# A change to a kernel

A Trainium2 kernel in raw Bass. Each change is traced through the code before it is run; then its result is given, and at the end why.

## The inputs

From the reference program:

~~~python
D_MODEL = 1024
BATCH = 1
SEQ = 256
DEPTH = 2
HEAD_DIM = 64
N_HEADS_A = 8
N_HEADS_B = 8
MOBA_BLOCK = 256
MOBA_TOPK = 3
MOBA_QCHUNK = 32
DILATED_PAIRS = ((128, 1), (512, 4), (2048, 16))
BAND_BLOCK = 128
ROPE_THETA = 10000.0
GDN_QK_HEADS = 8
GDN_V_HEADS = 16
GDN_HEAD_DIM = 128
GDN_CONV = 4
GDN_CHUNK = 64
N_EXPERTS = 32
N_GROUPS = 4
EXPERTS_PER_GROUP = N_EXPERTS // N_GROUPS
TOP_K = 2
D_FF_EXPERT = 512
MOE_BLOCK = 256
LN_EPS = 1e-5
NORM_EPS = 1e-6
NEG = -1e30
N_EVEN = (DEPTH + 1) // 2
N_ODD = DEPTH // 2
AB_HEADS = N_HEADS_A + N_HEADS_B
AB_IN = 3 * AB_HEADS * HEAD_DIM
AB_OUT = AB_HEADS * HEAD_DIM
GDN_QK = GDN_QK_HEADS * GDN_HEAD_DIM
GDN_V = GDN_V_HEADS * GDN_HEAD_DIM
GDN_CONV_CH = 2 * GDN_QK + GDN_V
GDN_IN = GDN_CONV_CH + GDN_V + 2 * GDN_V_HEADS
DEEPNORM_ALPHA = (2.0 * DEPTH) ** 0.25
DEEPNORM_BETA = (8.0 * DEPTH) ** -0.25
kernel_name = "moba_dilated_gdn_grouped_moe_deepnorm"
f32 = jnp.float32
_drawn_inputs = setup_inputs
def setup_inputs(seed: int = 0) -> dict:
    key = jax.random.key(seed)
    ks = jax.random.split(key, 20)
    def nrm(k, shape, scale):
        return jax.random.normal(k, shape, f32) * scale
    beta = DEEPNORM_BETA
    dt = jnp.exp(jax.random.uniform(ks[6], (N_ODD, GDN_V_HEADS), f32, math.log(1e-3), math.log(1e-1)))
    return {
        "x": nrm(ks[0], (BATCH, SEQ, D_MODEL), 1.0),
        "ab_w_in": nrm(ks[1], (N_EVEN, D_MODEL, AB_IN), D_MODEL ** -0.5),
        "ab_w_out": nrm(ks[2], (N_EVEN, AB_OUT, D_MODEL), beta * AB_OUT ** -0.5),
        "gdn_w_in": nrm(ks[3], (N_ODD, D_MODEL, GDN_IN), D_MODEL ** -0.5),
        "gdn_conv_w": nrm(ks[4], (N_ODD, GDN_CONV, GDN_CONV_CH), GDN_CONV ** -0.5),
        "gdn_a_log": jnp.log(jax.random.uniform(ks[5], (N_ODD, GDN_V_HEADS), f32, 1.0, 16.0)),
        "gdn_dt_bias": dt + jnp.log(-jnp.expm1(-dt)),
        "gdn_norm_g": 1.0 + nrm(ks[7], (N_ODD, GDN_HEAD_DIM), 0.02),
        "gdn_w_out": nrm(ks[8], (N_ODD, GDN_V, D_MODEL), beta * GDN_V ** -0.5),
        "mix_ln_g": 1.0 + nrm(ks[9], (DEPTH, D_MODEL), 0.02),
        "mix_ln_b": nrm(ks[10], (DEPTH, D_MODEL), 0.02),
        "router_w": nrm(ks[11], (D_MODEL, N_EXPERTS), D_MODEL ** -0.5),
        "router_bias": nrm(ks[12], (N_EXPERTS,), 0.01),
        "moe_w1": nrm(ks[13], (DEPTH, N_EXPERTS, D_MODEL, D_FF_EXPERT), D_MODEL ** -0.5),
        "moe_w3": nrm(ks[14], (DEPTH, N_EXPERTS, D_MODEL, D_FF_EXPERT), D_MODEL ** -0.5),
        "moe_w2": nrm(ks[15], (DEPTH, N_EXPERTS, D_FF_EXPERT, D_MODEL), beta * D_FF_EXPERT ** -0.5),
        "ffn_ln_g": 1.0 + nrm(ks[16], (DEPTH, D_MODEL), 0.02),
        "ffn_ln_b": nrm(ks[17], (DEPTH, D_MODEL), 0.02),
    }
def setup_inputs(seed=0):
    import zlib
    import numpy as np
    out = dict(_drawn_inputs(seed))
    spreads = {}
    factors = {'gdn_norm_g': 8.0}
    for name, (base, spread) in spreads.items():
        noise = np.random.default_rng([zlib.crc32(name.encode()), seed]).standard_normal(out[name].shape)
        drawn = base * np.exp(spread * noise) if base else spread * noise
        out[name] = __import__('jax').numpy.asarray(drawn.astype(out[name].dtype))
    for name, factor in factors.items():
        out[name] = (out[name] * factor).astype(out[name].dtype)
    return out
~~~

## The kernel

This version passes the check below. Parts that the changes do not touch are left out, as marked.

~~~python
from contextlib import ExitStack
import numpy as np
import concourse.bass as bass
from concourse import mybir
F32 = mybir.dt.float32
BF16 = mybir.dt.bfloat16
I32 = mybir.dt.int32
U32 = mybir.dt.uint32
U8 = mybir.dt.uint8
ALU = mybir.AluOpType
ACT = mybir.ActivationFunctionType
AX = mybir.AxisListType.X
P = 128
D = 1024
SEQ = 256
NT = SEQ // P
DJ = D // P
HALF = 512
ALPHA = (2.0 * 2) ** 0.25
# ... lines 20 to 25 left out
GH = 8
C = 64
NC_ = SEQ // C
GD = 128
GDN_SCALE = GD ** -0.5
NORM_EPS = 1e-6
# ... lines 32 to 37 stand in the diff
EG = NE // NG
FF = 512
CAP = 64
PASSES = SEQ // CAP
NIT = PASSES * NE
# ... lines 43 to 51 left out
for _n, _w in (("ident", P), ("ones", P), ("upper", P), ("mask_a", 384), ("mask_b", 384), ("cos", 64), ("sin", 64),
               ("iota", CAP), ("decay_mask", P)):
# ... lines 54 to 56 left out
def tables():
# ... lines 58 to 62 left out
    put("ident", p == np.arange(P)[None])
# ... lines 64 to 83 left out
class Own:
    def __init__(self, eng, sem):
        self.eng, self.sem, self.n, self.loop = eng, sem, 0, None
    def __call__(self, ins):
        ins.then_inc(self.sem, 1)
        self.n += 1
    def wait(self):
        self.eng.wait_ge(self.sem, self.n if self.loop is None else self.loop + self.n)
    def link(self, ins):
        self(ins)
        self.wait()
def build(nc, a, out):
    with ExitStack() as ctx:
# ... lines 97 to 104 left out
        arena = sb("arena", [P, 72 * 256])
# ... lines 106 to 113 left out
        mv = sb("mv", [P, NT, 2])
        spread = sb("spread", [P, NT, 3])
        eps = sb("eps", [P, 1])
        psum = [ctx.enter_context(nc.psum_tensor(f"bank{i}", [P, HALF], F32)) for i in range(8)]
        def k(name):
            at, w = COLS[name]
            return const[:, at:at + w]
        ident = k("ident")
        def area(kb, shape, dt=F32, size=4):
            n = int(np.prod(shape)) * size // 4
            at = int(kb * 256)
            v = arena[:, at:at + n]
            if dt != F32:
                v = v.bitcast(dt)
            if len(shape) == 1:
                return v
            names = "abcde"[:len(shape)]
            sizes = {n_: s for n_, s in zip(names[1:], shape[1:])}
            return v.rearrange(f"p ({' '.join(names)}) -> p {' '.join(names)}", **sizes)
        lnp = area(48, [2, D])
# ... lines 134 to 179 left out
        gq = area(0, [2, GH, SEQ])
        vtok = area(16, [NC_, GH, GD])
        ktok = area(32, [NC_, 4, GD])
        nlt = area(32, [4, NC_, P])
        tri = area(40, [4, NC_, P])
        ty = area(48, [4, NC_, P])
        triT = area(56, [4, NC_, P])
        att = area(64, [4, NC_, P])
        xc = area(32, [2, 2, TAPS - 1 + SEQ])
        cv = area(37, [2, 2, SEQ])
        ce = area(41, [2, 2, SEQ])
        vT = area(45, [2, NC_, 2, C])
        rn = area(49, [2, 2, SEQ])
        sq = area(64, [2, 2, SEQ])
        gT = area(53, [5, SEQ])
        state = y[:, 0, :].rearrange("p (h d) -> p h d", h=8)
        vnew = area(40, [2, GD])
        vdec = area(41, [2, GD])
        rres = area(42, [2, GD])
        oq = area(43, [2, GD])
        goT = area(0, [2 * GH, SEQ])
        zt = area(40, [4, HALF])
        gcol = sb("gcol", [P, 8, NC_ * GH])
        sdec = sb("sdec", [P, GH, NC_, 2])
# ... lines 204 to 208 left out
        gcT = sb("gcT", [16, SEQ])
        flag = sb("flag", [P, 2, 2], I32)
        const_in, small_in, x_in, ln_in, gdn_in, out_done = (sem(n) for n in ("const_in", "small_in", "x_in", "ln_in", "gdn_in", "out_done"))
        slot_full = [sem(f"slot_full{i}") for i in range(RING)]
        init = sem("init")
        own_act, own_dve = sem("own_act"), sem("own_dve")
        x_ready = sem("x_ready")
        xT_ps, xT_sb = sem("xT_ps"), sem("xT_sb")
        y_sb, var_sb, rstd_sb = sem("y_sb"), sem("var_sb"), sem("rstd_sb")
# ... lines 218 to 224 left out
        cw_ps, cw_sb = sem("cw_ps"), sem("cw_sb")
        ba_ps, ba_exp, ba_ab, ba_sp, gc_sb, col_ps, col_sb, col_exp = (
            sem(n) for n in ("ba_ps", "ba_exp", "ba_ab", "ba_sp", "gc_sb", "col_ps", "col_sb", "col_exp"))
        cv_ps, xc_sb, cv_sb, ce_sb, si_sb, sq_sb, ss_ps, qk_sb, vt_ps, vt_sb = (
            sem(n) for n in ("cv_ps", "xc_sb", "cv_sb", "ce_sb", "si_sb", "sq_sb", "ss_ps", "qk_sb", "vt_ps", "vt_sb"))
        row_ps, dm_sb, dt_sb, kk_ps, kk_sb = (sem(n) for n in ("row_ps", "dm_sb", "dt_sb", "kk_ps", "kk_sb"))
        ly_ps, ly_sb, tl_ps, tri_sb, tt_ps, tt_sb = (
            sem(n) for n in ("ly_ps", "ly_sb", "tl_ps", "tri_sb", "tt_ps", "tt_sb"))
        kt_ps, kt_sb, ks_ps, r_sb, oq_sb, tr2_ps, vn_sb, vd_sb, ao_ps, ao_sb, su_ps, st_sb = (
            sem(n) for n in ("kt_ps", "kt_sb", "ks_ps", "r_sb", "oq_sb", "tr2_ps", "vn_sb", "vd_sb", "ao_ps", "ao_sb",
                             "su_ps", "st_sb"))
        tri_init, dec_exp = sem("tri_init"), sem("dec_exp")
        ss_sb, rms_sb = sem("ss_sb"), sem("rms_sb")
# ... lines 238 to 278 left out
        def _(sp):
# ... lines 280 to 332 left out
            sp.dma_start(const[:], a["const"]).then_inc(const_in, 16)
# ... lines 334 to 348 left out
            for t in range(NT):
                sp.wait_ge(x_ready, 7 + t)
# ... lines 351 to 353 left out
        def _(pool):
            def load_ln(n, g, b):
                pool.dma_start(lnp[:, 0], g.partition_broadcast(P)).then_inc(ln_in, 16)
                pool.dma_start(lnp[:, 1], b.partition_broadcast(P)).then_inc(ln_in, 16)
            def parts(layer):
                for t in range(NT):
                    pool.wait_ge(part_act, 4 * layer + t + 1)
                    nc.gpsimd.tensor_tensor(out=res[:, t].rearrange("p (j q) -> p j q", j=DJ),
                                            in0=x[:, t].rearrange("p (q j) -> p j q", j=DJ), in1=xs[:, t, 0],
                                            op=ALU.subtract).then_inc(left_sb, 1)
                for t in range(NT):
                    pool.wait_ge(part_act, 4 * layer + 2 + t + 1)
                    nc.gpsimd.tensor_tensor(out=xs[:, t, 2], in0=res[:, t].rearrange("p (j q) -> p j q", j=DJ),
                                            in1=xs[:, t, 1], op=ALU.subtract).then_inc(xs_sb, 1)
            nc.gpsimd.memset(zeros_b[:], 0.0).then_inc(init, 1)
            nc.gpsimd.memset(flag[:], 0).then_inc(init, 1)
            nc.gpsimd.memset(eps[:], NORM_EPS).then_inc(init, 1)
            load_ln(0, a["mix_ln_g"][0], a["mix_ln_b"][0])
            pool.dma_start(levels_in, a["levels"].rearrange("p (n q) -> p n q", n=LEVELS)).then_inc(small_in, 16)
# ... lines 373 to 375 left out
            pool.wait_ge(x_ready, 2)
            load_ln(1, a["ffn_ln_g"][0], a["ffn_ln_b"][0])
            parts(0)
            pool.wait_ge(x_ready, 4)
            pool.dma_start(cw_in, a["gdn_conv_w"][0].rearrange("w (c p) -> (w c) p", p=P)).then_inc(gdn_in, 16)
            nc.gpsimd.memset(wba, 0.0).then_inc(init, 1)
            pool.wait_ge(init, 4)
            for i, at in enumerate((0, 32)):
                src = a["gdn_w_in"][0][:, QKV_CH + 2048 + 16 * i:QKV_CH + 2048 + 16 * (i + 1)]
                pool.dma_start(wba[:, :, at:at + 16], src.rearrange("(p j) n -> p j n", j=DJ)).then_inc(gdn_in, 16)
            pool.dma_start(ab[32:48, 0:1], a["gdn_dt_bias"].rearrange("o h -> h o")).then_inc(gdn_in, 16)
            pool.dma_start(ab[32:48, 1:2], a["gdn_a_log"].rearrange("o h -> h o")).then_inc(gdn_in, 16)
            for n in range(2):
                nc.gpsimd.memset(xc[:, n, :, 0:TAPS - 1], 0.0).then_inc(init, 1)
            pool.wait_ge(tl_ps, 2 * (LEVELS - 1) * 4)
            load_ln(2, a["mix_ln_g"][1], a["mix_ln_b"][1])
            pool.wait_ge(x_ready, 6)
            load_ln(3, a["ffn_ln_g"][1], a["ffn_ln_b"][1])
            parts(1)
        @block.tensor
        def _(pe):
            mm, transpose = nc.tensor.matmul, nc.tensor.transpose
            zeros_row = zeros_b[:].unsqueeze(1).to_broadcast([P, 4, P])
            def slot_ready(u):
                pe.wait_ge(slot_full[u % RING], 16 * (u // RING + 1))
            def transpose_x(n):
                for t in range(NT):
                    if n:
                        pe.wait_ge(x_ready, 2 * (n - 1) + 1 + t)
                        pe.wait_ge(mix_ps, 4 * n)
                        pe.wait_ge(y_sb, 2 * n)
                    for b in range(4):
                        for jj in range(2):
                            j = 2 * b + jj
                            last = transpose(psum[b][:, jj * SEQ + t * P:jj * SEQ + (t + 1) * P], x[:, t, j::DJ], ident)
                        if t:
                            last.then_inc(xT_ps, 1)
            def attention():
                pe.wait_ge(x_in, 16)
                pe.wait_ge(const_in, 16)
# ... lines 416 to 447 left out
                def scores(h):
                    e, pair, bank = h % 2, h // 2, psum[h % 2]
# ... lines 450 to 462 left out
                def values(h):
# ... lines 464 to 470 left out
                    mm(o[:, P:SEQ], vtk[:, 1, col], pT[:, h % 2, SEQ:3 * P], start=False, stop=True).then_inc(o_ps, 1)
# ... lines 472 to 488 left out
            def router(layer):
# ... lines 490 to 495 left out
                pe.wait_ge(init, 2)
# ... lines 497 to 508 left out
                mm(r[:, 2 * NE:3 * NE], ones_b[:], both_b[:, 1], start=False, stop=True).then_inc(rank_ps, 1)
            def gather(s, b, wait):
                pe.wait_ge(s.pick, wait + s.g)
# ... lines 512 to 520 left out
            def scatter(s, b, wait):
                pe.wait_ge(s.y, wait + s.g)
                pe.wait_ge(s.gpt, wait + s.z)
# ... lines 524 to 565 left out
            def moe(layer, u0):
# ... lines 567 to 575 left out
                for b in (0, 2, 1, 3):
                    mm(psum[b][:], zeros_b[:], zeros_row, start=False, stop=True).then_inc(mix_ps, 1)
            def gdn():
                transpose_x(2)
                pe.wait_ge(gdn_in, 80)
                transpose(psum[7][:, 0:P], cw_in, ident).then_inc(cw_ps, 1)
                pe.wait_ge(xT_sb, 12)
                for j in range(DJ):
                    last = mm(psum[3][0:48, 0:SEQ], wba[:, j], xT[:, j], start=(j == 0), stop=(j == DJ - 1))
                last.then_inc(ba_ps, 1)
                def project(n):
                    if n >= 2:
                        pe.wait_ge(xc_sb, n - 1)
                    for i in range(2):
# ... lines 590 to 593 left out
                        for j in range(DJ):
                            last = mm(psum[n % 2][:, i * SEQ:(i + 1) * SEQ],
# ... lines 596 to 598 left out
                def squares(m):
                    pe.wait_ge(sq_sb, m + 1)
                    if m >= 2:
                        pe.wait_ge(ss_sb, m // 2 * 2)
                    mm(psum[2 + 2 * (m % 2)][:], k("ones"), sq[:, m % 2].rearrange("p a b -> p (a b)"), start=True,
                       stop=True).then_inc(ss_ps, 1)
                def v_tokens(m):
                    h = m - 8
                    pe.wait_ge(si_sb, m + 1)
                    if h >= 2:
                        pe.wait_ge(vt_sb, h - 1)
# ... lines 610 to 618 stand in the diff
                        v_tokens(n - 2)
                    if n == 4:
                        pe.wait_ge(gc_sb, 1)
                        for w in range(2):
                            src = gT[0:16, 2] if w else gcT[:]
                            for c in range(NC_):
                                for e in range(2):
                                    last = mm(psum[3][e * C:(e + 1) * C, (w * NC_ + c) * GH:(w * NC_ + c + 1) * GH],
# ... lines 627 to 647 stand in the diff
                            bank = psum[4 + i % 4]
                            if h - 4 * half >= 2:
                                pe.wait_ge(kk_sb, i - 3)
                            for cc in range(2):
                                c = 2 * g + cc
                                src = gq[:, :, h, c * C:(c + 1) * C].unsqueeze(2).to_broadcast([P, 2, 2, C])
                                for e in range(2):
                                    last = mm(bank[e * C:(e + 1) * C, cc * 2 * P:(cc + 1) * 2 * P],
                                              gq[:, 1, h, c * C:(c + 1) * C], src, start=True, stop=True)
                            last.then_inc(kk_ps, 1)
                    for n in range(4):
                        pe.wait_ge(tri_init, 4 * half + n + 1)
                        for c in range(NC_):
                            last = transpose(psum[n][:, c * P:(c + 1) * P], triT[:, n, c], ident)
                        last.then_inc(tt_ps, 1)
                    for lv in range(1, LEVELS):
                        for n in range(4):
                            g = (half * (LEVELS - 1) + lv - 1) * 4 + n
                            pe.wait_ge(tt_sb, g + 1)
                            for c in range(NC_):
                                last = mm(psum[n][:, c * P:(c + 1) * P], nlt[:, n, c], tri[:, n, c], start=True, stop=True)
                            last.then_inc(ly_ps, 1)
                        for n in range(4):
                            g = (half * (LEVELS - 1) + lv - 1) * 4 + n
                            pe.wait_ge(ly_sb, g + 1)
                            for c in range(NC_):
                                left, right = (ty, triT) if lv == LEVELS - 1 else (triT, ty)
                                last = mm(psum[4 + n][:, c * P:(c + 1) * P], left[:, n, c], right[:, n, c], start=True,
                                          stop=True)
                            last.then_inc(tl_ps, 1)
                        if lv < LEVELS - 1:
                            for n in range(4):
                                g = (half * (LEVELS - 1) + lv - 1) * 4 + n
                                pe.wait_ge(tri_sb, g + 1)
# ... lines 682 to 687 stand in the diff
                                last = mm(psum[n][e * C:(e + 1) * C, c * P:(c + 1) * P],
                                          gq[:, 1, 4 * half + n, c * C:(c + 1) * C], ident, start=True, stop=True)
                        last.then_inc(kt_ps, 1)
                    pe.wait_ge(kt_sb, 4 * half + 4)
                    pe.wait_ge(tri_sb, (half + 1) * (LEVELS - 1) * 4)
                    def read_state(g):
# ... lines 694 to 702 left out
                        bank = psum[g % 2]
                        for w in (1, 0):
                            for e in range(2):
                                last = mm(bank[e * C:(e + 1) * C, w * P:(w + 1) * P], gq[:, w, h, c * C:(c + 1) * C],
                                          state[:, 2 * n + e], start=True, stop=True)
                        last.then_inc(ks_ps, 1)
                    def solve(g):
# ... lines 710 to 716 left out
                        rhs = rres[:, g % 2] if c else vtok[:, 0, 4 * half + n]
                        mm(psum[2 + g % 2][:, 0:P], triT[:, n, c], rhs, start=True, stop=True).then_inc(tr2_ps, 1)
                    def finish(g):
                        c, n = g // 4, g % 4
                        G = half * 16 + g
# ... lines 722 to 727 stand in the diff
                            if g >= 1:
                                pe.wait_ge(st_sb, half * 12 + g)
                            for e in range(2):
                                part = slice(e * C, (e + 1) * C)
                                last = mm(psum[6 + e][:, 0:P], ktok[part, c, n], vdec[part, g % 2], start=True, stop=True)
# ... lines 733 to 740 left out
                for zz in range(4):
# ... lines 742 to 744 left out
                    for cp in range(2):
# ... lines 746 to 748 left out
                        else:
                            pe.wait_ge(ao_sb, 32)
                        for cc in range(2):
                            c = 2 * cp + cc
                            for j in range(DJ):
                                for e in range(2):
                                    last = mm(psum[Z_BANKS[i % 4]][e * C:(e + 1) * C, cc * SEQ:(cc + 1) * SEQ],
                                              xT[:, j, c * C:(c + 1) * C], w[:, j, :, e], start=(j == 0), stop=(j == DJ - 1))
# ... lines 757 to 786 left out
        def _(act):
# ... lines 788 to 791 left out
            def inverse_root(n):
                for t in range(NT):
                    var, r = spread[:, t, 0:1], spread[:, t, 1:2]
                    act.wait_ge(var_sb, 2 * n + t + 1)
                    own.link(do(r, var, ACT.Ln))
                    do(r, r, ACT.Exp, scale=-0.5).then_inc(rstd_sb, 1)
# ... lines 798 to 832 left out
            def moe(layer):
                evacuate_xT(1 + 2 * layer)
                for t in range(NT):
                    act.wait_ge(x_ready, 4 * layer + 1 + t)
# ... lines 837 to 861 left out
            def gdn():
                evacuate_xT(2)
                act.wait_ge(cw_ps, 1)
# ... lines 865 to 871 left out
                for n in range(18):
                    if n < 16:
# ... lines 874 to 876 left out
                        else:
                            act.wait_ge(init, 6)
                        copy(xc[:, n % 2, :, TAPS - 1:], psum[n % 2][:].rearrange("p (i t) -> p i t", i=2)
                             ).then_inc(xc_sb, 1)
# ... lines 881 to 891 left out
                    if 4 <= n < 12 and n % 2 == 0:
# ... lines 893 to 899 left out
                        own.wait()
                        for i in range(2):
                            do(rn[:, i], rn[:, i], ACT.Exp, scale=-0.5).then_inc(ss_sb, 1)
                    if n == 5:
                        act.wait_ge(col_sb, 1)
                        do(gcol[:, 2], gcol[:, 0], ACT.Exp).then_inc(col_exp, 1)
                    if n >= 10:
                        h = n - 10
# ... lines 908 to 922 stand in the diff
                            copy(ty[:, n].rearrange("p c i -> p (c i)"), psum[n][:]).then_inc(ly_sb, 1)
                        for n in range(4 if lv < LEVELS - 1 else 0):
                            act.wait_ge(tt_ps, (half * (LEVELS - 1) + lv) * 4 + n + 1)
                            dst = triT if lv else tri
                            copy(dst[:, n].rearrange("p c i -> p (c i)"), psum[n][:]).then_inc(tt_sb, 1)
# ... lines 928 to 933 stand in the diff
                        u = c * GH + 4 * half + n
                        if g >= 1:
                            g1 = g - 1
                            G1 = G - 1
                            c, n = g1 // 4, g1 % 4
                            u = c * GH + 4 * half + n
                            act.wait_ge(tr2_ps, G1 + 1)
# ... lines 941 to 943 left out
                            copy(vnew[:, g1 % 2], psum[2 + g1 % 2][:, 0:P], scale=gcol[:, 1, u:u + 1]).then_inc(vn_sb, 1)
                        if g < 16 and g >= 4:
                            u = g // 4 * GH + 4 * half + g % 4
                            act.wait_ge(r_sb, G + 1)
                            if g >= 6:
                                act.wait_ge(ao_sb, G - 1)
                            copy(oq[:, g % 2], psum[g % 2][:, 0:P], scale=gcol[:, 3, u:u + 1]).then_inc(oq_sb, 1)
                act.wait_ge(ao_sb, 32)
                for u in range(32):
                    c, h = u // GH, u % GH
                    if u:
                        own.wait()
                    own(do(zt[:, 0, 0:P], vtok[:, c, h], ACT.Square, accum_out=gcol[:, 7, u:u + 1]))
                own.wait()
                own.link(do(gcol[:, 7], gcol[:, 7], ACT.Ln, bias=eps[:], scale=1.0 / GD))
                do(gcol[:, 7], gcol[:, 7], ACT.Exp, scale=-0.5).then_inc(rms_sb, 1)
                for i in range(10):
# ... lines 961 to 965 left out
                    if i >= 2:
# ... lines 967 to 969 left out
                        for hh in range(2):
                            dst = goT[:, 2 * (2 * zz + hh):2 * (2 * zz + hh) + 2, 2 * cp * C:2 * (cp + 1) * C]
                            ins = copy(dst.rearrange("p e (c i) -> p c e i", c=2),
                                       psum[2 + m % 2][:, 2 * hh * P:2 * (hh + 1) * P].rearrange(
                                           "p (c e i) -> p c e i", c=2, e=2))
                            if hh:
                                ins.then_inc(gt_sb, 1)
                            else:
                                own(ins)
# ... lines 979 to 984 left out
            moe(1)
            inverse_root(3)
        @block.vector
        def _(dve):
# ... lines 989 to 994 stand in the diff
                        col = slice(h * HALF, (h + 1) * HALF)
                        ins = v.scalar_tensor_tensor(out=y[:, t, col], in0=x[:, t, col], scalar=ALPHA,
                                                     in1=psum[2 * h + t][:], op0=ALU.mult, op1=ALU.add)
                        if h:
                            ins.then_inc(y_sb, 1)
                            dve.wait_ge(y_sb, 2 * n + t + 1)
                        else:
                            own.link(ins)
                        own(v.bn_stats(stats[:, t, h], y[:, t, col]))
                    own.wait()
# ... lines 1005 to 1023 stand in the diff
                sin = k("sin").rearrange("p (t a h d) -> p t a h d", t=NT, a=1, h=1)
                i = 0
                for n in range(6):
                    if n % 3 == 2:
                        continue
                    for t in range(NT):
# ... lines 1030 to 1037 left out
                        cb = cos[:, t, 0].to_broadcast([P, 16, 32])
                        sb_ = sin[:, t, 0].to_broadcast([P, 16, 32])
                        own(v.tensor_tensor(out=o3, in0=src, in1=cb, op=ALU.mult))
                        own.link(v.tensor_tensor(out=r3, in0=src, in1=sb_, op=ALU.mult))
                        own(v.tensor_tensor(out=o4[:, :, 0], in0=o4[:, :, 0], in1=r4[:, :, 1], op=ALU.subtract))
                        own.link(v.tensor_tensor(out=o4[:, :, 1], in0=o4[:, :, 1], in1=r4[:, :, 0], op=ALU.add))
# ... lines 1044 to 1049 left out
                for n in range(HEADS + 1):
                    if n < HEADS:
# ... lines 1052 to 1055 left out
                        v.scalar_tensor_tensor(out=s_sb[:, b], in0=psum[n % 2][:, 0:384], scalar=ATT_SCALE,
                                               in1=k("mask_a" if n < 8 else "mask_b"), op0=ALU.mult,
                                               op1=ALU.add).then_inc(s_read, 1)
# ... lines 1059 to 1074 left out
            def route(layer):
# ... lines 1076 to 1091 left out
                own.wait()
# ... lines 1093 to 1095 left out
                own.wait()
                for t in range(NT):
                    own(v.max_index(out=i8[:, t], in_max=m8[:, t], in_values=gsum[:, t]))
                own.wait()
# ... lines 1100 to 1107 left out
                own.wait()
                for t in range(NT):
                    own(v.max_index(out=i8[:, t], in_max=m8[:, t], in_values=ing[:, t]))
                own.wait()
# ... lines 1112 to 1124 left out
                own.wait()
# ... lines 1126 to 1132 left out
                dve.wait_ge(init, 2)
                v.tensor_copy(flag[:, layer, 0:1], cnt).then_inc(flag_sb, 1)
                own.wait()
            def experts(s, steps, base):
                o2 = Own(dve, s.own)
                o2.n = s.o
                def picks(n, b):
                    for t in range(NT):
                        at = pos[:, t, bass.ds(n + base, 1)]
                        o2(v.tensor_scalar(out=pick[:, b, t], in0=k("iota"), scalar1=at, scalar2=None, op0=ALU.is_equal))
                        ins = v.tensor_scalar(out=gpick[:, b, t], in0=k("iota").unsqueeze(1).to_broadcast([P, 2, CAP]),
# ... lines 1144 to 1146 left out
                    o2.wait()
# ... lines 1148 to 1188 left out
            def gdn():
# ... lines 1190 to 1208 left out
                own.wait()
                dve.sem_inc(gc_sb, 1)
                dve.wait_ge(cw_sb, 1)
                for n in range(18):
                    if n < 16:
                        b = n % 2
                        dve.wait_ge(xc_sb, n + 1)
                        if n >= 2:
                            dve.wait_ge(si_sb, n - 1)
                        for tap in range(TAPS):
# ... lines 1219 to 1227 left out
                            own.wait()
                        dve.sem_inc(cv_sb, 1)
                    if 1 <= n <= 16:
# ... lines 1231 to 1233 left out
                        if m < 8:
                            v.scalar_tensor_tensor(out=gq[:, m // 4, 2 * (m % 4):2 * (m % 4) + 2], in0=ce[:, b],
                                                   scalar=1.0, in1=cv[:, b], op0=ALU.add, op1=ALU.mult
                                                   ).then_inc(si_sb, 1)
                        else:
                            if m >= 10:
                                dve.wait_ge(vt_ps, m - 9)
                            for e in range(2):
                                own(v.scalar_tensor_tensor(out=vT[:, b, :, e], scalar=1.0,
                                                           in0=ce[:, b, e].rearrange("p (c i) -> p c i", c=NC_),
                                                           in1=cv[:, b, e].rearrange("p (c i) -> p c i", c=NC_),
                                                           op0=ALU.add, op1=ALU.mult))
                            own.wait()
                            dve.sem_inc(si_sb, 1)
                    if 5 <= n < 13 and n % 2:
                        for m in (n - 5, n - 4):
                            dve.wait_ge(ss_sb, m + 1)
# ... lines 1251 to 1253 left out
                    if n == 4:
                        dve.wait_ge(col_ps, 1)
                        own.link(v.tensor_copy(gcol[:, 0:2].rearrange("p w u -> p (w u)"), psum[3][:, 0:64]))
                        dve.sem_inc(col_sb, 1)
                    if n == 6:
                        dve.wait_ge(col_exp, 1)
                        own(v.tensor_scalar(out=gcol[:, 3], in0=gcol[:, 2], scalar1=GDN_SCALE, scalar2=None, op0=ALU.mult))
# ... lines 1261 to 1281 stand in the diff
                                                in0=rowv[part, :, e, C - 1],
                                                in1=gcol[part, 0].rearrange("p (c h) -> p c h", h=GH)[:, :, h],
# ... lines 1284 to 1289 stand in the diff
                        for g in range(2):
                            dve.wait_ge(kk_ps, 2 * h + g + 1)
                            bank = psum[4 + (2 * h + g) % 4]
                            for cc in range(2):
                                c = 2 * g + cc
                                u = c * GH + h
                                own(v.scalar_tensor_tensor(out=att[:, n, c], in0=ty[:, n, c], scalar=GDN_SCALE,
                                                           in1=bank[:, cc * 2 * P:(cc * 2 + 1) * P], op0=ALU.mult,
                                                           op1=ALU.mult))
                                own(v.scalar_tensor_tensor(out=nlt[:, n, c], in0=ty[:, n, c],
                                                           scalar=gcol[:, 6, u:u + 1],
                                                           in1=bank[:, (cc * 2 + 1) * P:(cc * 2 + 2) * P], op0=ALU.mult,
                                                           op1=ALU.mult))
                            own.wait()
                            dve.sem_inc(kk_sb, 1)
                        own.link(v.tensor_copy(triT[:, n], ident.unsqueeze(1).to_broadcast([P, NC_, P])))
                        v.copy_predicated(triT[:, n], levels[:, 0].unsqueeze(1).to_broadcast([P, NC_, P]),
                                          nlt[:, n]).then_inc(tri_init, 1)
                    for lv in range(1, LEVELS):
                        for n in range(4):
                            dve.wait_ge(tl_ps, (half * (LEVELS - 1) + lv - 1) * 4 + n + 1)
# ... lines 1311 to 1316 stand in the diff
                        if g < 16 and g // 4:
                            c, n = g // 4, g % 4
                            u = c * GH + 4 * half + n
                            dve.wait_ge(ks_ps, half * 12 + g - 4 + 1)
                            if g >= 2:
                                dve.wait_ge(tr2_ps, half * 16 + g - 1)
                            v.scalar_tensor_tensor(out=rres[:, g % 2], in0=psum[g % 2][:, P:2 * P],
                                                   scalar=gcol[:, 4, u:u + 1], in1=vtok[:, c, 4 * half + n],
                                                   op0=ALU.mult, op1=ALU.add).then_inc(r_sb, 1)
                        elif g < 16:
                            dve.sem_inc(r_sb, 1)
                        if 1 <= g <= 16:
                            g1 = g - 1
                            c, n = g1 // 4, g1 % 4
                            u = c * GH + 4 * half + n
                            dve.wait_ge(vn_sb, half * 16 + g1 + 1)
                            if c < NC_ - 1:
                                if g1 >= 2:
                                    dve.wait_ge(su_ps, half * 12 + g1 - 1)
                                v.tensor_scalar(out=vdec[:, g1 % 2], in0=vnew[:, g1 % 2],
                                                scalar1=gcol[:, 5, u:u + 1], scalar2=None, op0=ALU.mult).then_inc(vd_sb, 1)
                            else:
                                dve.sem_inc(vd_sb, 1)
                        if g >= 2:
# ... lines 1341 to 1345 left out
                            if c:
                                dve.wait_ge(oq_sb, half * 12 + g2 - 4 + 1)
                                v.tensor_tensor(out=dst, in0=psum[4 + g2 % 2][:, 0:P], in1=oq[:, g2 % 2],
                                                op=ALU.add).then_inc(ao_sb, 1)
                            else:
                                v.tensor_copy(dst, psum[4 + g2 % 2][:, 0:P]).then_inc(ao_sb, 1)
                            if c < NC_ - 1:
# ... lines 1353 to 1357 left out
                                own.wait()
# ... lines 1359 to 1396 left out
~~~

## The check

Each version is built for the chip and then run in the instruction-level simulator with its race detector on. The run must end, and the outputs must be finite and agree with the reference within bounds. A version can fail by a data race, a semaphore race, a deadlock, NaN or inf, wrong values, a read of memory that it has not written, or a refusal by the build. The simulator fills memory that was never written with NaN and refuses most reads of bytes that still belong to an earlier tile.

## Change 1, to the kernel above

~~~diff
--- before.py
+++ after.py
@@ -32,6 +32,7 @@
 TAPS = 4
 QKV_CH = 4096
 Z_BANKS = (0, 1, 4, 5)
+ROW_BANKS = (0, 4)
 LEVELS = 6
 NE = 32
 NG = 4
@@ -610,9 +611,22 @@
                     for c in range(NC_):
                         last = transpose(psum[6 + m % 2][:, c * P:(c + 1) * P], vT[:, m % 2, c].rearrange("p e i -> p (e i)"), ident)
                     last.then_inc(vt_ps, 1)
+                def decay_rows(half):
+                    for n in range(4):
+                        h = 4 * half + n
+                        bank = psum[ROW_BANKS[half] + n][:].rearrange("p (c e i) -> p c e i", c=NC_, e=2)
+                        for e in range(2):
+                            last = mm(bank[:, :, e], ident[0:16, 2 * h + e:2 * h + e + 1].to_broadcast([16, P]),
+                                      gcT[:], start=True, stop=True)
+                        last.then_inc(row_ps, 1)
                 for n in range(18):
                     if n < 16:
                         project(n)
+                    if n == 16:
+                        pe.wait_ge(xc_sb, 16)
+                        pe.wait_ge(ss_sb, 8)
+                        pe.wait_ge(col_sb, 1)
+                        decay_rows(0)
                     if 3 <= n < 11:
                         squares(n - 3)
                     if n >= 10:
@@ -627,21 +641,12 @@
                                               src[:, c * C:(c + 1) * C], ident[0:16, e:16:2], start=True, stop=True)
                         last.then_inc(col_ps, 1)
                 pe.wait_ge(qk_sb, 8)
-                pe.wait_ge(xc_sb, 16)
                 pe.wait_ge(vt_sb, 8)
-                pe.wait_ge(col_sb, 1)
                 for half in range(2):
                     hs = range(4 * half, 4 * half + 4)
                     if half:
                         pe.wait_ge(oq_sb, 12)
                         pe.wait_ge(ao_sb, 16)
-                    for h in hs:
-                        n = h - 4 * half
-                        bank = psum[n][:].rearrange("p (c e i) -> p c e i", c=NC_, e=2)
-                        for e in range(2):
-                            last = mm(bank[:, :, e], ident[0:16, 2 * h + e:2 * h + e + 1].to_broadcast([16, P]),
-                                      gcT[:], start=True, stop=True)
-                        last.then_inc(row_ps, 1)
                     for h in hs:
                         for g in range(2):
                             i = 2 * h + g
@@ -682,6 +687,9 @@
                                 for c in range(NC_):
                                     last = transpose(psum[n][:, c * P:(c + 1) * P], tri[:, n, c], ident)
                                 last.then_inc(tt_ps, 1)
+                    if half == 0:
+                        pe.wait_ge(tri_sb, (LEVELS - 1) * 4)
+                        decay_rows(1)
                     for n in range(4):
                         for c in range(NC_):
                             for e in range(2):
@@ -722,6 +730,8 @@
                         pe.wait_ge(vn_sb, G + 1)
                         if g >= 2:
                             pe.wait_ge(ao_sb, G - 1)
+                        elif half == 0:
+                            pe.wait_ge(dt_sb, 16)
                         mm(psum[4 + g % 2][:, 0:P], att[:, n, c], vnew[:, g % 2], start=True, stop=True).then_inc(ao_ps, 1)
                         if c < NC_ - 1:
                             pe.wait_ge(vd_sb, G + 1)
@@ -908,15 +918,17 @@
                         act.wait_ge(vt_ps, h + 1)
                         copy(vtok[:, :, h], psum[6 + h % 2][:].rearrange("p (c d) -> p c d", c=NC_),
                              scale=0.5).then_inc(vt_sb, 1)
-                for half in range(2):
+                def decays(half):
                     for n in range(4):
                         h = 4 * half + n
-                        rowv = psum[n][:].rearrange("p (c e i) -> p c e i", c=NC_, e=2)
+                        rowv = psum[ROW_BANKS[half] + n][:].rearrange("p (c e i) -> p c e i", c=NC_, e=2)
                         act.wait_ge(dm_sb, h + 1)
                         do(sdec[:, h], rowv[:, :, :, C - 1], ACT.Exp).then_inc(dt_sb, 1)
                         do(ty[:, n], ty[:, n], ACT.Exp).then_inc(dt_sb, 1)
                     dec = gcol[:, 5].rearrange("p (c h) -> p c h", h=GH)[:, :, 4 * half:4 * half + 4]
                     do(dec, dec, ACT.Exp).then_inc(dec_exp, 1)
+                decays(0)
+                for half in range(2):
                     for lv in range(LEVELS):
                         for n in range(4 if lv else 0):
                             act.wait_ge(ly_ps, (half * (LEVELS - 1) + lv - 1) * 4 + n + 1)
@@ -928,6 +940,8 @@
                     for n in range(4):
                         act.wait_ge(kt_ps, 4 * half + n + 1)
                         copy(ktok[:, :, n], psum[n][:].rearrange("p (c d) -> p c d", c=NC_)).then_inc(kt_sb, 1)
+                    if half == 0:
+                        decays(1)
                     for g in range(17):
                         G = half * 16 + g
                         c, n = g // 4, g % 4
@@ -989,6 +1003,19 @@
             v = nc.vector
             own = Own(dve, own_dve)
             def layer_norm(n):
+                def gained(t):
+                    own(v.scalar_tensor_tensor(out=y[:, t], in0=y[:, t], scalar=mv[:, t, 0:1], in1=lnp[:, 0],
+                                               op0=ALU.subtract, op1=ALU.mult))
+                def scaled(t):
+                    var, r, w = (spread[:, t, i:i + 1] for i in range(3))
+                    dve.wait_ge(rstd_sb, 2 * n + t + 1)
+                    own.link(v.tensor_tensor(out=w, in0=r, in1=r, op=ALU.mult))
+                    own.link(v.tensor_tensor(out=w, in0=w, in1=var, op=ALU.mult))
+                    own.link(v.tensor_scalar(out=w, in0=w, scalar1=-0.5, scalar2=1.5, op0=ALU.mult, op1=ALU.add))
+                    own.link(v.tensor_tensor(out=r, in0=r, in1=w, op=ALU.mult))
+                    v.scalar_tensor_tensor(out=x[:, t], in0=y[:, t], scalar=r, in1=lnp[:, 1], op0=ALU.mult,
+                                           op1=ALU.add).then_inc(x_ready, 1)
+                dve.wait_ge(ln_in, 32 * (n + 1))
                 for t in range(NT):
                     for h in range(2):
                         dve.wait_ge(mix_ps, 4 * n + 2 * t + h + 1)
@@ -1005,19 +1032,13 @@
                     own.link(v.bn_aggr(mv[:, t], stats[:, t]))
                     v.tensor_scalar(out=spread[:, t, 0:1], in0=mv[:, t, 1:2], scalar1=LN_EPS, scalar2=None,
                                     op0=ALU.add).then_inc(var_sb, 1)
-                dve.wait_ge(ln_in, 32 * (n + 1))
-                for t in range(NT):
-                    own(v.scalar_tensor_tensor(out=y[:, t], in0=y[:, t], scalar=mv[:, t, 0:1], in1=lnp[:, 0],
-                                               op0=ALU.subtract, op1=ALU.mult))
-                for t in range(NT):
-                    var, r, w = (spread[:, t, i:i + 1] for i in range(3))
-                    dve.wait_ge(rstd_sb, 2 * n + t + 1)
-                    own.link(v.tensor_tensor(out=w, in0=r, in1=r, op=ALU.mult))
-                    own.link(v.tensor_tensor(out=w, in0=w, in1=var, op=ALU.mult))
-                    own.link(v.tensor_scalar(out=w, in0=w, scalar1=-0.5, scalar2=1.5, op0=ALU.mult, op1=ALU.add))
-                    own.link(v.tensor_tensor(out=r, in0=r, in1=w, op=ALU.mult))
-                    v.scalar_tensor_tensor(out=x[:, t], in0=y[:, t], scalar=r, in1=lnp[:, 1], op0=ALU.mult,
-                                           op1=ALU.add).then_inc(x_ready, 1)
+                    gained(t)
+                    if t == 0 and n % 2 == 0:
+                        own.wait()
+                        scaled(0)
+                own.wait()
+                for t in range(NT if n % 2 else 1):
+                    scaled(t if n % 2 else 1)
             def attention():
                 dve.wait_ge(const_in, 16)
                 cos = k("cos").rearrange("p (t a h d) -> p t a h d", t=NT, a=1, h=1)
@@ -1261,21 +1282,19 @@
                         own(v.tensor_scalar(out=gcol[:, 4], in0=gcol[:, 2], scalar1=-1.0, scalar2=None, op0=ALU.mult))
                         own(v.tensor_scalar(out=gcol[:, 6], in0=gcol[:, 1], scalar1=-1.0, scalar2=None, op0=ALU.mult))
                         own.wait()
-                for half in range(2):
+                def decays(half):
                     for n in range(4):
                         h = 4 * half + n
                         dve.wait_ge(row_ps, h + 1)
                         if half:
-                            dve.wait_ge(ao_sb, 16)
                             dve.wait_ge(tl_ps, (LEVELS - 1) * 4)
+                        bank = psum[ROW_BANKS[half] + n]
                         for c in range(NC_):
                             u = c * GH + h
-                            ins = v.scalar_tensor_tensor(out=ty[:, n, c], in0=psum[n][:, c * P:(c + 1) * P],
-                                                         scalar=gcol[:, 0, u:u + 1], in1=k("decay_mask"),
-                                                         op0=ALU.subtract, op1=ALU.add)
-                            own(ins)
-                        own.wait()
-                        rowv = psum[n][:].rearrange("p (c e i) -> p c e i", c=NC_, e=2)
+                            own(v.scalar_tensor_tensor(out=ty[:, n, c], in0=bank[:, c * P:(c + 1) * P],
+                                                       scalar=gcol[:, 0, u:u + 1], in1=k("decay_mask"),
+                                                       op0=ALU.subtract, op1=ALU.add))
+                        rowv = bank[:].rearrange("p (c e i) -> p c e i", c=NC_, e=2)
                         for e in range(2):
                             part = slice(e * C, (e + 1) * C)
                             own(v.tensor_tensor(out=gcol[part, 5].rearrange("p (c h) -> p c h", h=GH)[:, :, h],
@@ -1284,6 +1303,10 @@
                                                 op=ALU.subtract))
                         own.wait()
                         dve.sem_inc(dm_sb, 1)
+                decays(0)
+                for half in range(2):
+                    if half:
+                        dve.wait_ge(ao_sb, 16)
                     for n in range(4):
                         h = 4 * half + n
                         dve.wait_ge(dt_sb, 2 * h + 2)
@@ -1311,6 +1334,8 @@
                             dst = triT if lv == LEVELS - 1 else tri
                             v.copy_predicated(dst[:, n], levels[:, lv].unsqueeze(1).to_broadcast([P, NC_, P]),
                                               psum[4 + n][:].rearrange("p (c i) -> p c i", c=NC_)).then_inc(tri_sb, 1)
+                    if half == 0:
+                        decays(1)
                     dve.wait_ge(dec_exp, half + 1)
                     own.link(v.memset(state, 0.0))
                     for g in range(18):
~~~

### Trace

1. The diff, in order.
 - `ROW_BANKS = (0, 4)` is a constant.
 - PE: `decay_rows(half)` writes banks 0 to 3 or 4 to 7 and increments `row_ps`. `decay_rows(0)` is issued inside the projection loop at n == 16.
 - PE: the waits on `xc_sb` and `col_sb` after the loop go, as does the old row block in `for half`.
 - PE: `decay_rows(1)` follows `tri_sb` 20 in half 0. `finish` gains a wait on `dt_sb` 16.
 - ACT: `decays(0)` runs before the halves and `decays(1)` after the half 0 `ktok` copies.
 - DVE: `layer_norm` is reordered, touching `y`, `spread`, `lnp`, `x`, `rstd_sb`, `x_ready`.
 - DVE: `decays(0)` follows the n loop, and `decays(1)` follows the half 0 levels. They touch `ty`, `gcol[:, 5]` and `dm_sb`. The wait on `ao_sb` 16 moves to the start of half 1.

2. Banks for `decay_rows(0)`. Banks 0 and 1 last held `project(14)` and `project(15)`, and `pe.wait_ge(xc_sb, 16)` covers their copies. `squares` writes banks 2 and 4. `ss_sb` rises by 2 at n = 4, 6, 8, 10, so 8 is its total, and each Exp follows `own.wait()`, so the bank 2 readers are done. Bank 3 is copied to `gcol` before `col_sb` reaches 1. The `v_tokens` banks are 6 and 7. The bank side is ordered. Operands `ident` and `gcT` are unchanged; PE has already waited on `gc_sb` at n = 4.

3. Where `row_ps` now stands in PE's order. At n = 16 PE issues `decay_rows(0)`, then `v_tokens(14)`; at n = 17 it issues `v_tokens(15)`. Formerly `pe.wait_ge(vt_sb, 8)` preceded the row matmuls, so `row_ps` 1 implied every V transpose was complete. Now `row_ps` reaches 4 before either of the last two transposes is issued.

4. Is anything in the arena shared between `vT` and `ty`? `area(kb, ...)` starts at kb * 256 floats, which is kb KiB per partition.
 - `vT = area(45, [2, NC_, 2, C])` has 2 * 4 * 2 * 64 = 1024 floats, 4 KiB: 45 to 49. Slot 1 is 47 to 49; its c = 2 is 48 to 48.5 and c = 3 is 48.5 to 49.
 - `ty = area(48, [4, NC_, P])` is 8 KiB: 48 to 56. `ty[:, 0, 0]` is 48 to 48.5 and `ty[:, 0, 1]` is 48.5 to 49.
 The first two blocks of `ty[:, 0]` are therefore exactly the last two of `vT` slot 1.

5. Who reads slot 1 last? `v_tokens(15)` transposes `vT[:, m % 2, c]` with m = 15, slot 1, for c = 0 to 3. It first waits on `si_sb` 16. DVE gives that with `dve.sem_inc(si_sb, 1)` at its n = 16. The transposes end with `vt_ps` 8.

6. What does DVE wait on between `si_sb` 16 and its first write of `ty`? Inside the loop at m = 15 the wait is `vt_ps` m - 9 = 6, which covers `v_tokens(13)`, the earlier user of slot 1. At n = 17 the guards `n < 16`, `1 <= n <= 16`, `5 <= n < 13`, `n == 4` and `n == 6` are all false. Then `decays(0)` waits only `dve.wait_ge(row_ps, 1)`; the `tl_ps` wait is under `if half`. It writes `ty[:, 0, 0]` from bank 0. By step 3, `row_ps` 1 says nothing about `v_tokens(15)`. The `own` waits concern DVE itself. No printed line orders this write after the PE read.

7. Could PE's order supply the missing edge by itself? The Trainium skill's big-picture page says engines run in parallel and synchronise only through semaphores. DVE's write at 48 KiB and PE's reads at 48 to 49 KiB are both released by nearby events: PE by `si_sb` 16, DVE by its own program order past that increment. PE may be transposing c = 0 while DVE already writes over c = 2. This follows to a failure.

8. The rest of `ty` in half 0. `rn` (49 to 53) is last consumed by DVE at n = 11, and DVE's `own.wait()` calls on later instructions, before `decays(0)`, cover that read. `gT` (53 to 58) overlaps `ty[:, 2]` and `ty[:, 3]`; its PE readers precede `col_ps`, which DVE waited on at n = 4. These close.

9. Half 1 rows. `pe.wait_ge(tri_sb, 20)` means DVE finished reading banks 4 to 7 of the last level. DVE waits `tl_ps` 20 before rewriting `ty`, so PE's last-level reads are complete. DVE's own `att` and `nlt` reads of `ty` lie behind `own.wait()`. `finish(0)` and `finish(1)` wait on `dt_sb` 16, which is 8 heads times 2; it also implies `dm_sb` 8, so DVE's and ACT's reads of banks 4 to 7 end before `ao` and the state updates use them. ACT reaches `decays(1)` after `kt_sb` 4, and PE issues the rows before the `ktok` transposes, so no cycle appears.

10. `layer_norm`. For n = 0 and 2, `scaled(0)` waits on `rstd_sb` 2n + 1, while ACT's `inverse_root` needs only `var_sb` 2n + 1 for it; no cycle. `gained(t)` updates `y[:, t]` after `bn_stats` was waited. For n odd, the trailing loop does t = 0 and 1; for n even, only t = 1. `x_ready` still rises by two per call. The `ln_in` wait precedes the first read of `lnp`. Writing `x[:, 0]` early leaves the t = 1 reads of `x[:, 1]` alone.

11. Weighing. Banks, counts and the normalisation close. The overlap of `ty[:, 0]` with `vT` slot 1 stays open on the printed code, because moving the row matmuls ahead of `v_tokens(15)` removed the `vt_sb` 8 cover that `row_ps` carried. Values might survive on a lucky schedule, but the two accesses have no ordering on any schedule, so the race detector should report this first.

Verdict before the run: it fails with a data race (chance of passing: 4 in 100).

### Result

The version failed with a data race.

~~~text
RaceCondition: Single-core race (core 0)
READ(arena) without proper synchronization with prior op WRITE(arena) which is DVE instruction #677, but this READ is only synchronized with DVE instructions through #676.
Prior Instruction I-6131 : DVE TensorScalarPtr wait:S[row_ps]>=1 out=[dt.float32@arena_set+12288:[[18432, 128], [1, 128]]] in=[dt.float32@bank0_set:[[512, 128], [1, 128]], dt.float32@gcol_set:[[256, 128], [1, 1]], dt.float32@const_set+1344:[[1472, 128], [1, 128]]] op0=AluOpType.subtract reverse0=False op1=AluOpType.add reverse1=False apply_transpose=False is_tensor_scalar_addr=False is_scalar_tensor_tensor=True is_tensor_tensor_scan=False negate_second_output=False  update:S[own_dve]++1
Current Instruction I-1799 :  PE Matmult out=[dt.float32@bank7_set+256:[[512, 128], [1, 128]]] in=[dt.float32@const_set:[[1472, 128], [1, 128]], dt.float32@arena_set+12288:[[18432, 128], [1, 128]]] start_tensor_calc=True stop_tensor_calc=True is_transpose=True tile_size=(128, 128) tile_position=(0, 0) 
~~~

## Trying a fix

Steps 4 to 6 found it: DVE #677 writes `ty[:, 0, 0]` at arena element 12288, which is 48 * 256, after `row_ps` 1 alone; PE transposes `vT` slot 1, c = 2, into bank 7 + 256. DVE must wait for `vt_ps` 8 before `decays(0)`, leaving the rows early.

~~~diff
--- before.py
+++ after.py
@@ -1304,4 +1304,5 @@
                         own.wait()
                         dve.sem_inc(dm_sb, 1)
+                dve.wait_ge(vt_ps, 8)
                 decays(0)
                 for half in range(2):
~~~

`vt_ps` reaches 8 when `v_tokens(15)` ends, so both `ty` blocks are written after its reads. PE needs only `si_sb` 16, already given, and ACT's earlier `vt_sb` copies, so no cycle forms. The half 1 rows use other waits that hold on the printed lines. What remains is a fault that this first report hid, in the reordered `layer_norm` or behind left-out lines. Chance of passing: 88 in 100.

The patched version passed the check.

The run confirms that the wait on `vt_ps` 8 cures the fault; the patched version was not run on a chip. It gives up only DVE's start on `decays(0)` before `v_tokens(15)` ends; the early row matmuls stay. Calling `decay_rows(0)` after `v_tokens(15)` would also order the two accesses (not run), but gives up the early row matmuls. "PE needs only `si_sb` 16" and the copies is false: `xc_sb` 16, `ss_sb` 8 and `col_sb` 1 also stand ahead. DVE has waited for the first two counts and given the third before it reaches the new wait, so still no cycle forms.

## Why change 1 failed

The rule is that two engines touching the same bytes, at least one of them writing, need a semaphore order between them. It comes from the message and from the Trainium skill's big-picture page, which calls unsynced access a real hazard. Before the change, `pe.wait_ge(vt_sb, 8)` ahead of the row matmuls protected the overlap. A chip could therefore transpose decay values into V (not run).

The trace in hindsight. The forecast was right. Steps 4 to 6 decided it: the shared kilobyte, the last reader, and a last cover on DVE that falls two counts short.

Step 3 overstates: "`row_ps` reaches 4 before either of the last two transposes is issued". The row matmuls are only issued first; the count rises at completion, and `v_tokens(14)` does not wait for it. The race needs only that `row_ps` 1 does not imply `vt_ps` 8.

Step 8 leans on left-out lines for the `rn` reader and for any `gT` reader other than PE. The patched version leaves what steps 8 to 10 discuss unchanged, so its pass clears those doubts for the simulator only.

To carry over. When a producer is issued earlier on its queue, list what the waits and instructions formerly ahead of it let its semaphore imply, then check in KiB whether the consumer's output overlays a buffer that a now later instruction still reads or writes.
